# A change to a kernel

A Trainium2 kernel in Tile. Each change is traced through the code before it is run; then its result is given, and at the end why.

## The inputs

From the reference program:

~~~python
D_MODEL = 1024
BATCH = 1
SEQ = 1024
DEPTH = 1
DEC_BATCH = 8
DEC_SEQ = 1
PAST_LEN = 8192
PAGE_SIZE = 128
D_A = D_MODEL
CHUNK = 128
GW_A = 128
G_A = D_A // GW_A
D_B = D_MODEL
H_B = 16
BW_B = D_B // H_B
CONV_W = 4
C_RG = 8.0
EPS = 1e-6
SPLIT_SIZES = (D_A, D_A, D_A, D_B, D_B, D_MODEL, D_MODEL)
SPLIT_IDX = tuple(int(s) for s in np.cumsum(SPLIT_SIZES)[:-1])
D_IN = int(sum(SPLIT_SIZES))
kernel_name = "hybrid_gmlp_rglru_decoder_step"
_drawn_inputs = setup_inputs
def setup_inputs(seed: int = 0) -> dict:
    key = jax.random.key(seed)
    ks = jax.random.split(key, 24)
    f32 = jnp.float32
    n = lambda k, shape, s: jax.random.normal(k, shape, f32) * s
    a0 = jax.random.uniform(ks[19], (DEPTH, D_B), f32, 0.9, 0.999)
    p = a0 ** (1.0 / C_RG)
    lam = jnp.log(p) - jnp.log1p(-p)
    return {
        "x_prompt": n(ks[0], (BATCH, SEQ, D_MODEL), 1.0),
        "x_sample": n(ks[1], (DEC_BATCH, DEC_SEQ, D_MODEL), 1.0),
        "c_prompt": n(ks[2], (BATCH, D_MODEL), 1.0),
        "c_sample": n(ks[3], (DEC_BATCH, D_MODEL), 1.0),
        "state_rglru_h": n(ks[4], (DEPTH, DEC_BATCH, D_B), 0.5),
        "state_conv": n(ks[5], (DEPTH, DEC_BATCH, CONV_W - 1, D_B), 1.0),
        "w_ada": n(ks[6], (DEPTH, D_MODEL, 3 * D_MODEL), 0.5 * D_MODEL ** -0.5),
        "b_ada": n(ks[7], (DEPTH, 3 * D_MODEL), 0.01),
        "norm_g": 1.0 + n(ks[8], (DEPTH, D_MODEL), 0.05),
        "w_in": n(ks[9], (DEPTH, D_MODEL, D_IN), D_MODEL ** -0.5),
        "v_norm_g": 1.0 + n(ks[10], (DEPTH, D_A), 0.05),
        "w_s": n(ks[11], (DEPTH, G_A, CHUNK, CHUNK), CHUNK ** -0.5),
        "b_s": 1.0 + n(ks[12], (DEPTH, G_A, CHUNK), 0.1),
        "conv_w": n(ks[13], (DEPTH, CONV_W, D_B), CONV_W ** -0.5),
        "conv_b": n(ks[14], (DEPTH, D_B), 0.01),
        "w_rg_a": n(ks[15], (DEPTH, H_B, BW_B, BW_B), BW_B ** -0.5),
        "b_rg_a": n(ks[16], (DEPTH, D_B), 0.01),
        "w_rg_x": n(ks[17], (DEPTH, H_B, BW_B, BW_B), BW_B ** -0.5),
        "b_rg_x": n(ks[18], (DEPTH, D_B), 0.01),
        "lam": lam,
        "w_pa": n(ks[20], (DEPTH, D_A, D_MODEL), D_A ** -0.5),
        "w_pb": n(ks[21], (DEPTH, D_B, D_MODEL), D_B ** -0.5),
        "w_out": n(ks[22], (DEPTH, D_MODEL, D_MODEL), D_MODEL ** -0.5),
        "final_g": 1.0 + n(ks[23], (D_MODEL,), 0.05),
    }
def setup_inputs(seed=0):
    import zlib
    import numpy as np
    out = dict(_drawn_inputs(seed))
    spreads = {}
    factors = {'b_s': 4.782, 'b_rg_a': 31.678, 'b_rg_x': 8.0}
    for name, (base, spread) in spreads.items():
        noise = np.random.default_rng([zlib.crc32(name.encode()), seed]).standard_normal(out[name].shape)
        drawn = base * np.exp(spread * noise) if base else spread * noise
        out[name] = __import__('jax').numpy.asarray(drawn.astype(out[name].dtype))
    for name, factor in factors.items():
        out[name] = (out[name] * factor).astype(out[name].dtype)
    return out
~~~

## The kernel

This version passes the check below. Parts that the changes do not touch are left out, as marked.

~~~python
from contextlib import ExitStack
import concourse.bass as bass
import concourse.tile as tile
from concourse import mybir
from concourse.masks import make_identity
from concourse._compat import with_exitstack
F32 = mybir.dt.float32
F32R = mybir.dt.float32r
AF = mybir.ActivationFunctionType
ALU = mybir.AluOpType
P = 128
D = 1024
KT = D // P
NP = 1024
NS = 8
T = NP + NS
NT = NP // P
CH = T // 3
HD = 512
NF = 3
EPS = 1e-6
EVAC_PRIO = 400
C_RG = 8.0
NSLOT = 41
O_U, O_V, O_GA, O_XB, O_GB, O_ZA, O_ZB = (i * D for i in range(7))
V_SH, V_SC, V_NG, V_CB, V_BE, V_BO, V_LAM, V_CW, V_END = 0, 8, 16, 24, 32, 40, 48, 56, 88
@with_exitstack
def tile_hybrid_step(
    ctx: ExitStack,
    tc: tile.TileContext,
    x_prompt: bass.AP,
    x_sample: bass.AP,
    c_prompt: bass.AP,
# ... lines 34 to 57 left out
    conv_prompt: bass.AP,
    h_sample: bass.AP,
    conv_sample: bass.AP,
    chunk_v_sample: bass.AP,
):
    nc = tc.nc
    V, A, G, TE = nc.vector, nc.scalar, nc.gpsimd, nc.tensor
    const = ctx.enter_context(tc.tile_pool(name="const", bufs=1))
    slots = ctx.enter_context(tc.tile_pool(name="slots", bufs=NSLOT))
    wst = ctx.enter_context(tc.tile_pool(name="wst", bufs=2))
    sml = ctx.enter_context(tc.tile_pool(name="sml", bufs=2))
    psp = ctx.enter_context(tc.tile_pool(name="psp", bufs=8, space=bass.MemoryType.PSUM))
    drm = ctx.enter_context(tc.tile_pool(name="drm", bufs=1, space=bass.MemoryType.DRAM))
    win = w_in[0]
    wada = w_ada[0]
    def ctile(shape, name, dt=F32):
        return const.tile(shape, dt, tag=name, name=name)
    def slot(name, shape=None, dt=F32):
        t = slots.tile([P, T], dt, tag="s", name=name)
        if shape is None:
            return t[:, 0:T]
        n = 1
        for d in shape[1:]:
            n *= d
        v = t[:, 0:n]
        if len(shape) == 3:
            v = v.rearrange("p (a b) -> p a b", a=shape[1])
        elif len(shape) == 4:
            v = v.rearrange("p (a b c) -> p a b c", a=shape[1], b=shape[2])
        return v
    def bank(name):
        return psp.tile([P, HD], F32, tag="ps", name=name)
    def split(hi, lo, src):
        A.activation(hi, src, AF.Copy)
        V.tensor_tensor(lo, src, hi.bitcast(F32), ALU.subtract)
    last_w = [None]
    def load_raw(name, shape, parts):
        raw = wst.tile(shape, F32, tag="raw", name=f"raw_{name}", bufs=3)
        for dst, src in parts(raw):
            last_w[0] = nc.sync.dma_start(out=dst, in_=src).ins
        return raw
    def load_split(name, shape, parts):
        raw = load_raw(name, shape, parts)
        hi = wst.tile(shape, F32R, tag="hi", name=f"hi_{name}")
        lo = wst.tile(shape, F32R, tag="lo", name=f"lo_{name}")
        split(hi[:], lo[:], raw[:])
        return hi, lo
    def load_w(name, w2d, col):
        return load_split(
            name,
            [P, KT, P],
            lambda r: [(r[:], w2d[:, col : col + P].rearrange("(k p) n -> p k n", p=P))],
        )
    def product(name, w, xs):
        hi, lo = w
        for c in range(3):
            ps = bank(f"ps_{name}_{c}")
            sl = slice(c * CH, (c + 1) * CH)
            n = 0
            for k in range(KT):
                xh, xl = xs[k]
                for lhs, rhs in ((hi, xh), (hi, xl), (lo, xh)):
                    TE.matmul(
                        ps[:, :CH], lhs[:, k, :], rhs[:, sl], start=(n == 0), stop=(n == 3 * KT - 1)
                    )
# ... lines 123 to 127 left out
    G.memset(nhalf, -0.5)
    wup = bank("wup")
    def warm(n):
        for _ in range(n):
            TE.matmul(wup[:, 0:P], ident, ident, start=True, stop=True)
    pre_act = ctile([P, 2], "pre_act")
    A.activation(pre_act, nhalf, AF.Silu)
    def inv_rms(name, ss, rows, n):
        ms = sml.tile([P, 8], F32, tag="ms", name=f"ms_{name}", bufs=4)
        rs = sml.tile([P, 8], F32, tag="rs", name=f"rs_{name}", bufs=4)
        V.tensor_scalar(ms[:rows, :n], ss, 1.0 / D, EPS, ALU.mult, ALU.add)
        G.tensor_tensor(
            rs[:rows, :n], ms[:rows, :n], nhalf[:rows, 0:1].broadcast_to([rows, n]), ALU.pow
        )
        return rs[:rows, :n]
    crow = sml.tile([72, P], F32, tag="rows", name="crow")
    nc.sync.dma_start(out=crow[0:64, :], in_=c_sample.rearrange("b (k p) -> (b k) p", p=P))
    nc.sync.dma_start(out=crow[64:72, :], in_=c_prompt.rearrange("b (k p) -> (b k) p", p=P))
    def ada_parts(kt, half):
        rows = wada[half * HD : (half + 1) * HD]
        return lambda r: [
            (
                r[:, :, j * P : (j + 1) * P],
                rows[:, j * D + kt * P : j * D + (kt + 1) * P].rearrange("(k p) n -> p k n", p=P),
            )
            for j in range(2)
        ]
    def ada_raw(kt):
        out = []
        for q in range(2):
            raw = slot(f"raw_ada{kt}_{q}", [P, 4, 2 * P])
            for dst, src in ada_parts(kt, q)(raw):
                last_w[0] = nc.sync.dma_start(out=dst, in_=src).ins
            out.append(raw)
        return out
    def ada_split(kt, raws):
        out = []
        for q in range(2):
            hi = wst.tile([P, 4, 2 * P], F32R, tag="hi", name=f"hi_ada{kt}_{q}")
            lo = wst.tile([P, 4, 2 * P], F32R, tag="lo", name=f"lo_ada{kt}_{q}")
            split(hi[:], lo[:], raws[q][:])
            out.append((hi, lo))
        return out
    A.activation(crow, crow, AF.Silu)
    scp = ctile([P, KT, 42], "scp", F32R)
    scf = ctile([P, KT, 10], "scf")
    G.memset(scp[:].bitcast(F32), 0.0)
    psc = bank("psc")
    TE.transpose(psc[:, 0:72], crow, ident[0:72, 0:72])
    for dst, src in (
        (slice(0, 8), psc[:, 0:64].rearrange("p (b k) -> p k b", b=8)),
        (slice(8, 9), psc[:, 64:72].rearrange("p (k o) -> p k o", o=1)),
    ):
        V.tensor_copy(scf[:, :, dst], src)
        A.activation(scp[:, :, dst], src, AF.Copy)
        V.tensor_tensor(
            scp[:, :, dst.start + 32 : dst.stop + 32],
            src,
            scp[:, :, dst].bitcast(F32),
            ALU.subtract,
        )
    warm(14)
    junk = ctile([P, D], "junk", mybir.dt.bfloat16)
    def x_src(tt):
        return x_prompt[0, tt * P : (tt + 1) * P, :] if tt < NT else x_sample[:, 0, :]
    def x_tile(tt):
        rows = P if tt < NT else NS
        xt = slot(f"x{tt}", [P, D])
        nc.sync.dma_start(out=xt[:rows], in_=x_src(tt))
        ss = sml.tile([P, 1], F32, tag="ssx", name=f"ssx{tt}", bufs=4)
        A.activation(junk[:rows], xt[:rows], AF.Square, accum_out=ss[:rows])
        rs = inv_rms(f"x{tt}", ss[:rows], rows, 1)
        V.tensor_scalar(xt[:rows], xt[:rows], rs, None, ALU.mult)
        return xt
    vec = ctile([P, V_END], "vec")
    def vec_load(eng, parts):
        a = parts[0][0]
        e = parts[-1][0] + parts[-1][1].shape[0] // P
        vrow = sml.tile([e - a, P], F32, tag="rows", name=f"vrow{a}")
        for off, src in parts:
            if isinstance(src, tuple):
                c0 = src[2]
                with tc.issue_after(last_w[0]):
                    for q in range(2):
                        eng.dma_start(
                            out=vrow[off - a : off - a + KT, 64 * q : 64 * q + 64],
                            in_=src[q].rearrange("(k p) -> k p", p=P)[:, c0 : c0 + 64],
                        )
                continue
            n = src.shape[0] // P
            if eng is not G:
                with tc.issue_after(last_w[0]):
                    eng.dma_start(
                        out=vrow[off - a : off - a + n, :], in_=src.rearrange("(k p) -> k p", p=P)
                    )
                continue
            eng.dma_start(
                out=vrow[off - a : off - a + n, :], in_=src.rearrange("(k p) -> k p", p=P)
            )
        return vrow, a, e
    def vec_fin(vrow, a, e):
        ps = bank(f"vec{a}")
        TE.transpose(ps[:, 0 : e - a], vrow, ident[0 : e - a, 0 : e - a])
        A.activation(vec[:, a:e], ps[:, 0 : e - a], AF.Copy)
    vl0 = vec_load(G, [(V_SH, b_ada[0, 0 : 2 * D]), (V_NG, norm_g[0])])
    xts = {0: x_tile(0)}
    adar = {0: ada_raw(0)}
    for tt in (1, 2, 3):
        xts[tt] = x_tile(tt)
    sc1 = ctile([P, KT], "sc1")
    av = ctile([P, KT, 9], "av")
    sv = ctile([P, KT, 9], "sv")
    adaps = {}
    def ada_any(kt):
        if kt < NF:
            ada_full(kt, adar[kt])
        else:
            ada_mm(kt, ada_split(kt, adar[kt]))
    def ada_mm(kt, hl):
        ps = adaps[kt] = bank(f"ada{kt}")
        for kk in range(KT):
            hi, lo = hl[kk // 4]
            for j, w in enumerate((hi, lo)):
                TE.matmul(
                    ps[0:41, 0 : 2 * P],
                    scp[:, kk, 0:41],
                    w[:, kk % 4, :],
                    start=(kk == 0 and j == 0),
                    stop=(kk == KT - 1 and j == 1),
                )
    def ada_full(kt, raw):
        ps = adaps[kt] = bank(f"ada{kt}")
        for kk in range(KT):
            TE.matmul(
                ps[0:9, 0 : 2 * P],
                scf[:, kk, 0:9],
                raw[kk // 4][:, kk % 4, :],
                start=(kk == 0),
                stop=(kk == KT - 1),
            )
    def ada_fin(kt):
        ps = adaps[kt]
        at = sml.tile([9, 2, P], F32, tag="at", name=f"at{kt}")
        atv = at[:].rearrange("p j n -> p (j n)")
        if kt < NF:
            A.activation(atv, ps[0:9, 0 : 2 * P], AF.Copy)
        else:
            A.activation(atv, ps[32:41, 0 : 2 * P], AF.Copy)
            V.tensor_tensor(atv, ps[0:9, 0 : 2 * P], atv, ALU.add)
        p2 = ps[:, 2 * P : HD]
        for j in range(2):
            TE.transpose(p2[:, 16 * j : 16 * j + 9], at[:, j, :], ident[0:9, 0:9])
        V.tensor_scalar(sv[:, kt, :], p2[:, 0:9], vec[:, V_SH + kt : V_SH + kt + 1], None, ALU.add)
        V.tensor_scalar(
            av[:, kt, :],
            p2[:, 16:25],
            sc1[:, kt : kt + 1],
            vec[:, V_NG + kt : V_NG + kt + 1],
            ALU.add,
            ALU.mult,
        )
    h = [(slot(f"hh{k}", dt=F32R), slot(f"hl{k}", dt=F32R)) for k in range(KT)]
    def make_h(kt, t0, n=4):
        ps = bank(f"ht{kt}_{t0}")
        for j in range(n):
            TE.transpose(ps[:, j * P : (j + 1) * P], xts[t0 + j][:, kt * P : (kt + 1) * P], ident)
        hh, hl = h[kt]
        sl = slice(t0 * P, (t0 + n) * P)
        pv = ps[:, 0 : n * P]
        a8, s8 = av[:, kt, 8:9], sv[:, kt, 8:9]
        A.activation(hh[:, sl], pv, AF.Identity, bias=s8, scale=a8)
        V.tensor_scalar(pv, pv, a8, s8, ALU.mult, ALU.add)
        V.tensor_tensor(hl[:, sl], pv, hh[:, sl].bitcast(F32), ALU.subtract)
    def make_hs():
        ps = bank("hts")
        for kt in range(KT):
            TE.transpose(
                ps[:, kt * NS : (kt + 1) * NS],
                xts[NT][0:NS, kt * P : (kt + 1) * P],
                ident[0:NS, 0:NS],
            )
        pq = ps[:, 0 : KT * NS].rearrange("p (k b) -> p k b", k=KT)
        V.tensor_tensor(pq, pq, av[:, :, 0:8], ALU.mult)
        V.tensor_tensor(pq, pq, sv[:, :, 0:8], ALU.add)
        split(hsp[:, :, 0:8], hsp[:, :, 32:40], pq)
        for kt in range(KT):
            split(h[kt][0][:, NP:T], h[kt][1][:, NP:T], pq[:, kt])
    hsp = ctile([P, KT, 42], "hsp", F32R)
    G.memset(hsp[:].bitcast(F32), 0.0)
    wv = {}
    def wv_load(kt, half):
        c0 = O_V + half * HD
        raw = load_raw(
            f"wv{kt}_{half}",
            [P, HD],
            lambda r: [(r[:], win[kt * P : (kt + 1) * P, c0 : c0 + HD])],
        )
        hi, lo = slot(f"wvh{kt}_{half}", [P, HD], F32R), slot(f"wvl{kt}_{half}", [P, HD], F32R)
        split(hi[:], lo[:], raw[:])
        wv[kt, half] = (hi, lo)
    def tok_mm(ps, xhl, whl, k, rows, c0, sl):
        xh, xl = xhl
        wh, wl = whl
        for j, (a, b) in enumerate(((xh, wh), (xl, wh), (xh, wl))):
            TE.matmul(
                ps[0:rows, 0 : sl.stop - sl.start],
                a[:, c0 : c0 + rows],
                b[:, sl],
                start=(k == 0 and j == 0),
                stop=(k == KT - 1 and j == 2),
            )
    def packed_mm(ps, pk, whl, k, sl):
        for j, b in enumerate(whl):
            TE.matmul(
                ps[0:41, :],
                pk[:, k, 0:41],
                b[:, sl],
                start=(k == 0 and j == 0),
                stop=(k == KT - 1 and j == 1),
            )
    def unpack(dst, ps, n):
        A.activation(dst, ps[32 : 32 + n, :], AF.Copy)
        V.tensor_tensor(dst, ps[0:n, :], dst, ALU.add)
    h0s = slice(0, HD)
    wv_load(0, 0)
    adar[1] = ada_raw(1)
    for tt in (4, 5):
        xts[tt] = x_tile(tt)
    ada_full(0, adar[0])
    warm(14)
    with tc.high_priority():
        vec_fin(*vl0)
        V.tensor_scalar(sc1, vec[:, V_SC : V_SC + KT], 1.0, None, ALU.add)
        ada_fin(0)
    make_h(0, 0, 2)
    make_h(0, 2, 2)
    adar[2] = ada_raw(2)
    ada_any(1)
    vps = {tt: bank(f"v{tt}_0") for tt in range(6)}
    for kt in range(KT):
        if kt + 1 < KT:
            wv_load(kt + 1, 0)
        if kt == 0:
            for tt in (6, 7, 8):
                xts[tt] = x_tile(tt)
        if kt + 3 < KT:
            adar[kt + 3] = ada_raw(kt + 3)
        for tt in range(4):
            tok_mm(vps[tt], h[kt], wv[kt, 0], kt, P, tt * P, h0s)
        if kt == 0:
            with tc.high_priority():
                ada_fin(1)
            make_h(0, 4, 2)
        if kt + 1 < KT:
            make_h(kt + 1, 0)
        if kt + 2 < KT:
            ada_any(kt + 2)
        for tt in range(4, 6):
            tok_mm(vps[tt], h[kt], wv[kt, 0], kt, P, tt * P, h0s)
        if kt + 2 < KT:
            with tc.high_priority():
                ada_fin(kt + 2)
        if kt == 0:
            make_h(1, 4, 2)
        elif kt + 1 < KT:
            make_h(kt + 1, 4)
        if kt in (1, 2):
            make_h(kt - 1, 6, 2)
    make_hs()
    vl1 = vec_load(
        nc.sync,
        [
            (V_CB, conv_b[0]),
            (V_BE, (b_rg_a[0], b_rg_x[0], 0)),
            (V_BO, (b_rg_x[0], b_rg_a[0], 64)),
# ... lines 403 to 405 left out
    )
    vec_fin(*vl1)
    vg = {}
    ssv = ctile([P, NT, 2], "ssv")
    def v_evac(tt, half, ps):
        for j in range(4):
            g = half * 4 + j
            if g not in vg:
                vg[g] = slot(f"vg{g}", [P, NT, P])
            V.tensor_copy(vg[g][:, tt, :], ps[:, j * P : (j + 1) * P])
        A.activation(junk[:, 0:HD], ps, AF.Square, accum_out=ssv[:, tt, half : half + 1])
    vsr = slot("vsr", [P, D])[0:NS]
    def v_tile(tt, half):
        ps = bank(f"v{tt}_{half}")
        for k in range(KT):
            if tt < NT:
                tok_mm(ps, h[k], wv[k, half], k, P, tt * P, h0s)
            else:
                packed_mm(ps, hsp, wv[k, half], k, h0s)
        if tt < NT:
            v_evac(tt, half, ps)
        else:
            unpack(vsr[:, half * HD : (half + 1) * HD], ps, NS)
    for tt in range(6):
        v_evac(tt, 0, vps[tt])
    for k in range(4):
        wv_load(k, 1)
    v_tile(6, 0)
    for k in range(4, KT):
        wv_load(k, 1)
    v_tile(7, 0)
    v_tile(8, 0)
    v_tile(8, 1)
    vss = ctile([P, 1], "vss")
    A.activation(junk[:NS], vsr, AF.Square, accum_out=vss[:NS])
    rvs = inv_rms("vs", vss[:NS], NS, 1)
    vgb = slot("vgb", [P, D])[0:NS]
    with tc.issue_after(last_w[0]):
        nc.sync.dma_start(out=vgb, in_=v_norm_g[0].partition_broadcast(NS))
    V.scalar_tensor_tensor(vsr, vsr, rvs, vgb, ALU.mult, ALU.mult)
    nc.sync.dma_start(out=chunk_v_sample[0, :, 0, :], in_=vsr)
    wsr = slot("wsr", [P, KT, P])
    bsb = slot("bsb", [P, D])
    with tc.issue_after(last_w[0]):
        nc.sync.dma_start(out=wsr, in_=w_s[0].rearrange("g t s -> t g s"))
        nc.sync.dma_start(out=bsb, in_=b_s[0].rearrange("g t -> (g t)").partition_broadcast(P))
    vgr = sml.tile([KT, P], F32, tag="rows", name="vgr")
    with tc.issue_after(last_w[0]):
        nc.sync.dma_start(out=vgr, in_=v_norm_g[0].rearrange("(k p) -> k p", p=P))
    vst = ctile([P, KT, NS], "vst")
    vgc = ctile([P, KT], "vgc")
    w00 = ctile([P, KT], "w00")
    wsq = []
    def spatial_consts():
        ones1 = sml.tile([1, P], F32, tag="rows", name="ones1")
        G.memset(ones1, 1.0)
        pst = bank("pst")
        TE.matmul(pst[:, 80 : 80 + KT], ones1, wsr[0:1, :, 0], start=True, stop=True)
        for k in range(KT):
            TE.transpose(
                pst[:, k * NS : (k + 1) * NS], vsr[0:NS, k * P : (k + 1) * P], ident[0:NS, 0:NS]
            )
        TE.transpose(pst[:, 64 : 64 + KT], vgr, ident[0:KT, 0:KT])
        A.activation(w00, pst[:, 80 : 80 + KT], AF.Copy)
        A.activation(vst, pst[:, 0:64].rearrange("p (k b) -> p k b", k=KT), AF.Copy)
        A.activation(vgc, pst[:, 64 : 64 + KT], AF.Copy)
        G.affine_select(
            out=wsr,
            in_=wsr,
            pattern=[[0, KT], [-1, P]],
            compare_op=ALU.is_ge,
            fill=0.0,
            base=0,
            channel_multiplier=1,
        )
        for half in range(2):
            wsb = slot(f"wsb{half}", [P, 4, 2 * P], F32R).rearrange("p g (a t) -> p g a t", a=2)
            wsq.append(wsb)
            ps = bank(f"wst{half}")
            for j in range(4):
                TE.transpose(ps[:, j * P : (j + 1) * P], wsr[:, half * 4 + j, :], ident)
            split(wsb[:, :, 0, :], wsb[:, :, 1, :], ps[:, :].rearrange("p (g t) -> p g t", g=4))
    for tt in range(NT):
        v_tile(tt, 1)
        if tt == 2:
            spatial_consts()
    ssv1 = ctile([P, NT], "ssv1")
    V.tensor_tensor(ssv1, ssv[:, :, 0], ssv[:, :, 1], ALU.add)
    rsv = ctile([P, NT], "rsv")
    V.tensor_copy(rsv, inv_rms("v", ssv1[:], P, NT))
    vn = {}
    ya, yb, mg = [], [], []
    sas, sbs, xbs, scan_out = {}, {}, {}, {}
    t1s, conv_out = {}, {}
    mad = [drm.tile([P, T], F32, tag=f"mad{m}", name=f"mad{m}") for m in range(KT)]
    ofm = ctile([P, 20, KT], "ofm")
    def v_norm(g):
        vnh, vnl = slot(f"vnh{g}", [P, NT, P], F32R), slot(f"vnl{g}", [P, NT, P], F32R)
        V.tensor_tensor(
            vg[g][:],
            vg[g][:],
            rsv[:].rearrange("p (j o) -> p j o", o=1).broadcast_to([P, NT, P]),
            ALU.mult,
        )
        split(vnh[:], vnl[:], vg[g][:])
        vn[g] = (vnh, vnl)
    def do_ga(g, w):
        t1 = t1s[g] = slot(f"t1_{g}")
        for ps, sl in product(f"ga{g}", w, h):
            A.activation(t1[:, sl], ps, AF.Silu)
    def do_u(g, w):
        t1 = t1s[g]
        for ps, sl in product(f"u{g}", w, h):
            V.tensor_tensor(t1[:, sl], ps, t1[:, sl], ALU.mult)
    def do_sp(g, w):
# ... lines 521 to 525 left out
        for pr in range(4):
            ps = bank(f"sp{g}_{pr}")
            for j in range(2):
                n = pr * 2 + j
                c0 = j * 2 * P
                TE.matmul(ps[:, c0 : c0 + 2 * P], vnh[:, n, :], wcat, start=True, stop=False)
                TE.matmul(
                    ps[:, c0 + P : c0 + 2 * P], vnl[:, n, :], wsb[:, 0, :], start=False, stop=True
                )
            pv = ps[:, :].rearrange("p (j a t) -> p j a t", j=2, a=2)
            tv = t3[:, pr * 2 * P : (pr + 1) * 2 * P].rearrange("p (j t) -> p j t", j=2)
            bv = (
# ... lines 538 to 540 left out
            )
            V.scalar_tensor_tensor(tv, pv[:, :, 1, :], vgc[:, g : g + 1], bv, ALU.mult, ALU.add)
            V.scalar_tensor_tensor(tv, pv[:, :, 0, :], vgc[:, g : g + 1], tv, ALU.mult, ALU.add)
        V.scalar_tensor_tensor(
            t3[:, NP:T],
            vst[:, g, :],
            w00[:, g : g + 1],
            bsb[:, g * P : g * P + 1].broadcast_to([P, NS]),
            ALU.mult,
            ALU.add,
        )
        V.tensor_tensor(t3[:], t3[:], t1[:], ALU.mult)
        yh, yl = slot(f"yah{g}", dt=F32R), slot(f"yal{g}", dt=F32R)
        split(yh[:], yl[:], t3[:])
        ya.append((yh, yl))
        if g + 1 < KT:
            v_norm(g + 1)
    mark = {}
    def do_za(m, w):
        sa = sas[m] = slot(f"sa{m}")
        for ps, sl in product(f"za{m}", w, h):
            mark["act"] = A.activation(sa[:, sl], ps, AF.Sigmoid).ins
    def do_pa(m, w):
        sa = sas[m]
        for ps, sl in product(f"pa{m}", w, ya):
            V.tensor_tensor(sa[:, sl], ps, sa[:, sl], ALU.mult)
        nc.sync.dma_start(out=mad[m], in_=sa)
    def col(off, i):
        return vec[:, off + i : off + i + 1]
    crg = ctile([P, KT], "crg")
    ncrg = ctile([P, KT], "ncrg")
    pre = ctile([P, KT, NS], "pre")
    sth = ctile([P, 256], "sth")
    h0v = sth[:, 0:64].rearrange("p (b k) -> p k b", b=NS)
    bd = []
    def do_rgconsts(_, w):
        strow = sml.tile([64, P], F32, tag="rows", name="strow")
        srow = [sml.tile([96, P], F32, tag="rows", name=f"srow{j}") for j in range(2)]
        scv = state_conv[0].rearrange("b w (k p) -> (b w k) p", p=P)
        with tc.issue_after(last_w[0]):
            nc.sync.dma_start(
                out=strow, in_=state_rglru_h[0].rearrange("b (k p) -> (b k) p", p=P)
            )
            for j in range(2):
                nc.sync.dma_start(out=srow[j], in_=scv[j * 96 : (j + 1) * 96, :])
            nc.sync.dma_start(out=conv_sample[0, :, 0:2, :], in_=state_conv[0, :, 1:3, :])
        pss = bank("pss")
        TE.transpose(pss[:, 0:64], strow, ident[0:64, 0:64])
        for j in range(2):
            TE.transpose(pss[:, 64 + 96 * j : 160 + 96 * j], srow[j], ident[0:96, 0:96])
        A.activation(sth, pss[:, 0:256], AF.Copy)
        stv = sth[:, 64:256].rearrange("p (b w k) -> p w k b", b=NS, w=3)
        for i in range(KT):
            V.tensor_scalar(
                pre[:, i, :], stv[:, 0, i, :], col(V_CW, i), col(V_CB, i), ALU.mult, ALU.add
            )
            for k in (1, 2):
                V.scalar_tensor_tensor(
# ... lines 599 to 602 left out
                    ALU.mult,
                    ALU.add,
                )
        lamv = vec[:, V_LAM : V_LAM + KT]
        le = ctile([P, KT], "le")
        with tc.issue_after(mark["act"]):
            A.activation(le, lamv, AF.Abs)
            A.activation(le, le, AF.Exp, scale=-1.0)
        l1 = ctile([P, KT], "l1")
        V.tensor_scalar(l1, le, 2.0, None, ALU.add)
        V.reciprocal(l1, l1)
        V.tensor_tensor(l1, l1, le, ALU.mult)
        l2 = ctile([P, KT], "l2")
        V.tensor_tensor(l2, l1, l1, ALU.mult)
        l3 = ctile([P, KT], "l3")
        V.tensor_scalar(l3, l2, 1.0 / 15, 1.0 / 13, ALU.mult, ALU.add)
        for n in (11, 9, 7, 5, 3, 1):
            V.tensor_tensor(l3, l3, l2, ALU.mult)
            V.tensor_scalar(l3, l3, 1.0 / n, None, ALU.add)
        V.tensor_tensor(l3, l3, l1, ALU.mult)
        V.tensor_scalar(l3, l3, 2.0, None, ALU.mult)
        V.tensor_scalar(l2, lamv, -1.0, 0.0, ALU.mult, ALU.max)
        V.tensor_tensor(l3, l3, l2, ALU.add)
        V.tensor_scalar(crg, l3, C_RG, None, ALU.mult)
        V.tensor_scalar(ncrg, l3, -C_RG, None, ALU.mult)
        for q in range(2):
            rgw = slot(f"rgw{q}", [P, 4, 4, 64])
            with tc.issue_after(last_w[0]):
                for wr, order in ((w_rg_a, (0, 3)), (w_rg_x, (1, 2))):
                    wv4 = wr[0, 8 * q : 8 * q + 8].rearrange("(i hh) p j -> hh p i j", hh=2)
                    for hd, c in enumerate(order):
                        for r in (0, 64):
                            nc.sync.dma_start(out=rgw[r : r + 64, :, c, :], in_=wv4[hd])
            bd.append(rgw)
        bdt = slot("bdt", [P, 4, 2 * P], F32R)
        bd.append([bdt[:, j, :].rearrange("p (g n) -> p g n", g=2) for j in range(4)])
    def do_xb(i, w):
        xx = slot(f"xb{i}", [P, NP + 3])
        G.memset(xx[:, 0:3], 0.0)
        for ps, sl in product(f"xb{i}", w, h):
            n = min(sl.stop, NP) - sl.start
            with tc.high_priority(offset=EVAC_PRIO):
                A.activation(xx[:, sl.start + 3 : sl.start + 3 + n], ps[:, 0:n], AF.Copy)
                if n < CH:
                    A.activation(ofm[:, 12:20, i], ps[:, n:CH], AF.Copy)
        xbs[i] = xx
# ... lines 649 to 661 left out
        for xt, r, q in ((xe, slice(0, 64), slice(64, P)), (xo, slice(64, P), slice(0, 64))):
# ... lines 663 to 665 left out
        raw = bd[i // 4][:, i % 4].rearrange("p (g a) j -> p g (a j)", g=2)
# ... lines 667 to 694 left out
        A.activation(th, r, AF.Tanh, scale=crg[:, i : i + 1])
# ... lines 696 to 709 left out
        for c, (ps, sl) in enumerate(product(f"gb{i}", w, h)):
# ... lines 711 to 720 left out
    def y_rnn(i, after):
        gr = scan_out[i, "g"]
        V.tensor_tensor(gr[:], gr[:], scan_out[i][:], ALU.mult)
        yh, yl = slot(f"ybh{i}", dt=F32R), slot(f"ybl{i}", dt=F32R)
        split(yh[:], yl[:], gr[:])
        yb.append((yh, yl))
    def do_zb(m, w):
        sb = sbs[m] = slot(f"sb{m}")
        for ps, sl in product(f"zb{m}", w, h):
            A.activation(sb[:, sl], ps, AF.Copy if m < 2 else AF.Sigmoid)
        if m == 1:
            with tc.issue_after(mark["act"]):
                for q in range(2):
                    A.activation(sbs[q], sbs[q], AF.Sigmoid)
    def do_states(_, w):
        pso = [bank(f"pso{j}") for j in range(2)]
        orow = [sml.tile([96, P], F32, tag="rows", name=f"orow{j}") for j in range(2)]
# ... lines 738 to 741 left out
        for dst, a, n in (
            (h_prompt[0].rearrange("b (k p) -> (b k) p", p=P), 0, 8),
            (conv_prompt[0, 0].rearrange("w (k p) -> (w k) p", p=P), 8, 24),
            (h_sample[0].rearrange("b (k p) -> (b k) p", p=P), 32, 64),
        ):
# ... lines 747 to 754 left out
    def do_gate(k, w):
# ... lines 756 to 766 left out
        if k == KT - 1:
            gsm = gts["s"] = slot("gsm", [P, D])[0:9]
            gbc = gts["p"] = slot("gbc", [P, D])
            grow = drm.tile([1, D], F32, tag="grow", name="grow")
# ... lines 771 to 777 left out
    def do_pb(m, w):
        ma = slot(f"ma{m}")
        with tc.issue_after(last_w[0]):
            nc.sync.dma_start(out=ma, in_=mad[m])
        sb = sbs[m]
        mh, ml = slot(f"mgh{m}", dt=F32R), slot(f"mgl{m}", dt=F32R)
        for ps, sl in product(f"pb{m}", w, yb):
            V.tensor_tensor(sb[:, sl], ps, sb[:, sl], ALU.mult)
            V.tensor_tensor(sb[:, sl], sb[:, sl], ma[:, sl], ALU.add)
            split(mh[:, sl], ml[:, sl], sb[:, sl])
        split(hsp[:, m, 0:8], hsp[:, m, 32:40], sb[:, NP:T])
        mg.append((mh, ml))
# ... lines 790 to 810 left out
    def fetch():
        if not todo:
            return
        kind, i = todo.pop(0)
        if kind == "gate":
            ready[kind, i] = load_split(
                f"gate{i}", [P, D], lambda r: [(r[:], wada[i * P : (i + 1) * P, 2 * D : 3 * D])]
            )
        else:
            w2d, off = wsrc[kind]
            ready[kind, i] = load_w(f"{kind}{i}", w2d, off + i * P)
    wo = {}
    def wo_load(k):
        raw = load_raw(f"wo{k}", [P, D], lambda r: [(r[:], w_out[0][k * P : (k + 1) * P, :])])
        hi, lo = slot(f"woh{k}", [P, D], F32R), slot(f"wol{k}", [P, D], F32R)
        split(hi[:], lo[:], raw[:])
        wo[k] = (hi, lo)
# ... lines 828 to 848 left out
    def y_dst(tt):
        return y_prompt[0, tt * P : (tt + 1) * P, :] if tt < NT else y_sample[:, 0, :]
    def halves(step):
        return [slice(c, c + step) for c in range(0, D, step)]
    xr, ssq = {}, {}
    def residual(tt, ps, sl, n):
        rows = P if tt < NT else NS
        if tt not in xr:
# ... lines 857 to 859 left out
            ssq[tt] = sml.tile([P, 4], F32, tag="sso", name=f"sso{tt}", bufs=4)
# ... lines 861 to 872 left out
    def finish(tt, n):
        rows = P if tt < NT else NS
        ss = ssq[tt]
        for j in range(1, n):
            V.tensor_tensor(ss[0:rows, 0:1], ss[0:rows, 0:1], ss[0:rows, j : j + 1], ALU.add)
        rs = inv_rms(f"o{tt}", ss[0:rows, 0:1], rows, 1)
        V.tensor_scalar(xr[tt][:, 0:HD], xr[tt][:, 0:HD], rs, None, ALU.mult)
        A.activation(xr[tt][:, HD:D], xr[tt][:, HD:D], AF.Copy, scale=rs)
        for sl in halves(HD):
            nc.sync.dma_start(out=y_dst(tt)[:, sl], in_=xr[tt][:, sl])
# ... lines 883 to 886 left out
        for tt, half in first:
            tok_mm(po[tt, half], mg[k], wo[k], k, P, tt * P, hs[half])
    for tt, half in first:
# ... lines 890 to 894 left out
    for tt in (8, 4, 5, 6, 7):
        parts = hs if tt != 7 else [slice(0, HD), slice(HD, HD + 256), slice(HD + 256, D)]
        for n, sl in enumerate(parts):
# ... lines 898 to 905 left out
_INS = [
# ... lines 907 to 910 left out
_OUTS = [
# ... lines 912 to 914 left out
def kernel(**inputs):
# ... lines 916 to 919 left out
    arrays, args = {}, []
    for name in _INS:
        a = np.ascontiguousarray(inputs[name])
        arrays[f"in_{name}_dram"] = a
        args.append(
            nc.dram_tensor(
# ... lines 926 to 928 left out
    for i, shape in enumerate(_OUTS):
        args.append(nc.dram_tensor(f"out_{i}_dram", shape, F32, kind="ExternalOutput").ap())
# ... lines 931 to 935 left out
~~~

## The check

Each version is built for the chip and then run in the instruction-level simulator with its race detector on. The run must end, and the outputs must be finite and agree with the reference within bounds. A version can fail by a data race, a semaphore race, a deadlock, NaN or inf, wrong values, a read of memory that it has not written, or a refusal by the build. The simulator fills memory that was never written with NaN and refuses most reads of bytes that still belong to an earlier tile. Tile gives a tile its slot at its first write; tiles of one tag take their slots in the order in which the code first writes them, while other ready work may be reordered; a deadlock over slots is found when the kernel is built.

## Change 1, to the kernel above

~~~diff
--- before.py
+++ after.py
@@ -17,13 +17,22 @@
 NT = NP // P
 CH = T // 3
 HD = 512
-NF = 3
+NF = 2
 EPS = 1e-6
 EVAC_PRIO = 400
 C_RG = 8.0
 NSLOT = 41
 O_U, O_V, O_GA, O_XB, O_GB, O_ZA, O_ZB = (i * D for i in range(7))
 V_SH, V_SC, V_NG, V_CB, V_BE, V_BO, V_LAM, V_CW, V_END = 0, 8, 16, 24, 32, 40, 48, 56, 88
+class InOrder:
+    def __init__(self, tc, eng, on):
+        self.tc, self.eng, self.on = tc, eng, on
+    def __getattr__(self, name):
+        f = getattr(self.eng, name)
+        def call(*args, **kwargs):
+            ins = f(*args, **kwargs)
+            return self.tc.keep_in_program_order(ins) if self.on[0] else ins
+        return call
 @with_exitstack
 def tile_hybrid_step(
     ctx: ExitStack,
@@ -61,7 +70,9 @@
     chunk_v_sample: bass.AP,
 ):
     nc = tc.nc
-    V, A, G, TE = nc.vector, nc.scalar, nc.gpsimd, nc.tensor
+    in_order = [False]
+    V, A, TE = (InOrder(tc, e, in_order) for e in (nc.vector, nc.scalar, nc.tensor))
+    G = nc.gpsimd
     const = ctx.enter_context(tc.tile_pool(name="const", bufs=1))
     slots = ctx.enter_context(tc.tile_pool(name="slots", bufs=NSLOT))
     wst = ctx.enter_context(tc.tile_pool(name="wst", bufs=2))
@@ -155,50 +166,47 @@
     def ada_raw(kt):
         out = []
         for q in range(2):
-            raw = slot(f"raw_ada{kt}_{q}", [P, 4, 2 * P])
+            if kt < 7:
+                raw = slot(f"raw_ada{kt}_{q}", [P, 4, 2 * P])
+            else:
+                raw = wst.tile([P, 4, 2 * P], F32, tag="raw", name=f"raw_ada{kt}_{q}", bufs=3)
             for dst, src in ada_parts(kt, q)(raw):
                 last_w[0] = nc.sync.dma_start(out=dst, in_=src).ins
             out.append(raw)
         return out
-    def ada_split(kt, raws):
-        out = []
-        for q in range(2):
-            hi = wst.tile([P, 4, 2 * P], F32R, tag="hi", name=f"hi_ada{kt}_{q}")
-            lo = wst.tile([P, 4, 2 * P], F32R, tag="lo", name=f"lo_ada{kt}_{q}")
-            split(hi[:], lo[:], raws[q][:])
-            out.append((hi, lo))
-        return out
+    adas = {}
+    def ada_split(kt, q):
+        hi = wst.tile([P, 4, 2 * P], F32R, tag="hi", name=f"hi_ada{kt}_{q}")
+        lo = wst.tile([P, 4, 2 * P], F32R, tag="lo", name=f"lo_ada{kt}_{q}")
+        split(hi[:], lo[:], adar[kt][q][:])
+        adas[kt, q] = (hi, lo)
+    in_order[0] = True
     A.activation(crow, crow, AF.Silu)
     scp = ctile([P, KT, 42], "scp", F32R)
     scf = ctile([P, KT, 10], "scf")
     G.memset(scp[:].bitcast(F32), 0.0)
     psc = bank("psc")
     TE.transpose(psc[:, 0:72], crow, ident[0:72, 0:72])
-    for dst, src in (
-        (slice(0, 8), psc[:, 0:64].rearrange("p (b k) -> p k b", b=8)),
-        (slice(8, 9), psc[:, 64:72].rearrange("p (k o) -> p k o", o=1)),
-    ):
-        V.tensor_copy(scf[:, :, dst], src)
-        A.activation(scp[:, :, dst], src, AF.Copy)
-        V.tensor_tensor(
-            scp[:, :, dst.start + 32 : dst.stop + 32],
-            src,
-            scp[:, :, dst].bitcast(F32),
-            ALU.subtract,
-        )
-    warm(14)
+    pscv = psc[:, 0:72].rearrange("p (b k) -> p k b", b=9)
+    V.tensor_copy(scf[:, :, 0:9], pscv)
+    A.activation(scp[:, :, 0:9], pscv, AF.Copy)
+    V.tensor_tensor(scp[:, :, 32:41], pscv, scp[:, :, 0:9].bitcast(F32), ALU.subtract)
+    warm(3)
     junk = ctile([P, D], "junk", mybir.dt.bfloat16)
     def x_src(tt):
         return x_prompt[0, tt * P : (tt + 1) * P, :] if tt < NT else x_sample[:, 0, :]
-    def x_tile(tt):
+    xts = {}
+    def x_load(tt):
+        xt = xts[tt] = slot(f"x{tt}", [P, D])[0 : P if tt < NT else NS]
+        last_w[0] = nc.sync.dma_start(out=xt, in_=x_src(tt)).ins
+    xrs = {}
+    def x_rms(tt):
         rows = P if tt < NT else NS
-        xt = slot(f"x{tt}", [P, D])
-        nc.sync.dma_start(out=xt[:rows], in_=x_src(tt))
         ss = sml.tile([P, 1], F32, tag="ssx", name=f"ssx{tt}", bufs=4)
-        A.activation(junk[:rows], xt[:rows], AF.Square, accum_out=ss[:rows])
-        rs = inv_rms(f"x{tt}", ss[:rows], rows, 1)
-        V.tensor_scalar(xt[:rows], xt[:rows], rs, None, ALU.mult)
-        return xt
+        A.activation(junk[:rows], xts[tt], AF.Square, accum_out=ss[:rows])
+        xrs[tt] = inv_rms(f"x{tt}", ss[:rows], rows, 1)
+    def x_scale(tt, eng):
+        eng.tensor_scalar(xts[tt], xts[tt], xrs[tt], None, ALU.mult)
     vec = ctile([P, V_END], "vec")
     def vec_load(eng, parts):
         a = parts[0][0]
@@ -230,50 +238,62 @@
         TE.transpose(ps[:, 0 : e - a], vrow, ident[0 : e - a, 0 : e - a])
         A.activation(vec[:, a:e], ps[:, 0 : e - a], AF.Copy)
     vl0 = vec_load(G, [(V_SH, b_ada[0, 0 : 2 * D]), (V_NG, norm_g[0])])
-    xts = {0: x_tile(0)}
     adar = {0: ada_raw(0)}
-    for tt in (1, 2, 3):
-        xts[tt] = x_tile(tt)
+    x_load(0)
+    wvr = {}
+    def wv_raw(kt):
+        raw = wvr[kt] = wst.tile([P, 2, HD], F32, tag="raw", name=f"raw_wv{kt}", bufs=3)
+        for half in range(2):
+            c0 = O_V + half * HD
+            last_w[0] = nc.sync.dma_start(
+                out=raw[:, half], in_=win[kt * P : (kt + 1) * P, c0 : c0 + HD]
+            ).ins
+    wv_raw(0)
+    x_load(1)
+    adar[1] = ada_raw(1)
+    wv_raw(1)
+    x_load(2)
+    adar[2] = ada_raw(2)
     sc1 = ctile([P, KT], "sc1")
     av = ctile([P, KT, 9], "av")
     sv = ctile([P, KT, 9], "sv")
     adaps = {}
-    def ada_any(kt):
-        if kt < NF:
-            ada_full(kt, adar[kt])
-        else:
-            ada_mm(kt, ada_split(kt, adar[kt]))
-    def ada_mm(kt, hl):
-        ps = adaps[kt] = bank(f"ada{kt}")
-        for kk in range(KT):
-            hi, lo = hl[kk // 4]
-            for j, w in enumerate((hi, lo)):
+    def ada_mm(kt, q):
+        if q == 0:
+            adaps[kt] = bank(f"ada{kt}")
+        ps = adaps[kt]
+        for k in range(4):
+            for j, w in enumerate(adas[kt, q]):
                 TE.matmul(
                     ps[0:41, 0 : 2 * P],
-                    scp[:, kk, 0:41],
-                    w[:, kk % 4, :],
-                    start=(kk == 0 and j == 0),
-                    stop=(kk == KT - 1 and j == 1),
+                    scp[:, 4 * q + k, 0:41],
+                    w[:, k, :],
+                    start=(q == 0 and k == 0 and j == 0),
+                    stop=(q == 1 and k == 3 and j == 1),
                 )
-    def ada_full(kt, raw):
-        ps = adaps[kt] = bank(f"ada{kt}")
-        for kk in range(KT):
+    def ada_full(kt, q):
+        if q == 0:
+            adaps[kt] = bank(f"ada{kt}")
+        for k in range(4):
             TE.matmul(
-                ps[0:9, 0 : 2 * P],
-                scf[:, kk, 0:9],
-                raw[kk // 4][:, kk % 4, :],
-                start=(kk == 0),
-                stop=(kk == KT - 1),
-            )
-    def ada_fin(kt):
+                adaps[kt][0:9, 0 : 2 * P],
+                scf[:, 4 * q + k, 0:9],
+                adar[kt][q][:, k, :],
+                start=(q == 0 and k == 0),
+                stop=(q == 1 and k == 3),
+            )
+    ats = {}
+    def ada_at(kt):
         ps = adaps[kt]
-        at = sml.tile([9, 2, P], F32, tag="at", name=f"at{kt}")
+        at = ats[kt] = sml.tile([9, 2, P], F32, tag="at", name=f"at{kt}")
         atv = at[:].rearrange("p j n -> p (j n)")
         if kt < NF:
             A.activation(atv, ps[0:9, 0 : 2 * P], AF.Copy)
         else:
             A.activation(atv, ps[32:41, 0 : 2 * P], AF.Copy)
             V.tensor_tensor(atv, ps[0:9, 0 : 2 * P], atv, ALU.add)
+    def ada_ss(kt):
+        ps, at = adaps[kt], ats[kt]
         p2 = ps[:, 2 * P : HD]
         for j in range(2):
             TE.transpose(p2[:, 16 * j : 16 * j + 9], at[:, j, :], ident[0:9, 0:9])
@@ -286,24 +306,31 @@
             ALU.add,
             ALU.mult,
         )
-    h = [(slot(f"hh{k}", dt=F32R), slot(f"hl{k}", dt=F32R)) for k in range(KT)]
-    def make_h(kt, t0, n=4):
+    h = {}
+    def make_ht(kt, t0, n):
         ps = bank(f"ht{kt}_{t0}")
         for j in range(n):
             TE.transpose(ps[:, j * P : (j + 1) * P], xts[t0 + j][:, kt * P : (kt + 1) * P], ident)
+        return ps, kt, t0, n
+    def put_h(ps, kt, t0, n):
+        if kt not in h:
+            h[kt] = slot(f"hh{kt}", dt=F32R), slot(f"hl{kt}", dt=F32R)
         hh, hl = h[kt]
         sl = slice(t0 * P, (t0 + n) * P)
         pv = ps[:, 0 : n * P]
         a8, s8 = av[:, kt, 8:9], sv[:, kt, 8:9]
         A.activation(hh[:, sl], pv, AF.Identity, bias=s8, scale=a8)
-        V.tensor_scalar(pv, pv, a8, s8, ALU.mult, ALU.add)
-        V.tensor_tensor(hl[:, sl], pv, hh[:, sl].bitcast(F32), ALU.subtract)
+        hf = hl[:, sl].bitcast(F32)
+        V.tensor_scalar(hf, pv, a8, s8, ALU.mult, ALU.add)
+        V.tensor_tensor(hl[:, sl], hf, hh[:, sl].bitcast(F32), ALU.subtract)
+    def make_h(kt, t0, n):
+        put_h(*make_ht(kt, t0, n))
     def make_hs():
         ps = bank("hts")
         for kt in range(KT):
             TE.transpose(
                 ps[:, kt * NS : (kt + 1) * NS],
-                xts[NT][0:NS, kt * P : (kt + 1) * P],
+                xts[NT][:, kt * P : (kt + 1) * P],
                 ident[0:NS, 0:NS],
             )
         pq = ps[:, 0 : KT * NS].rearrange("p (k b) -> p k b", k=KT)
@@ -315,20 +342,20 @@
     hsp = ctile([P, KT, 42], "hsp", F32R)
     G.memset(hsp[:].bitcast(F32), 0.0)
     wv = {}
-    def wv_load(kt, half):
-        c0 = O_V + half * HD
-        raw = load_raw(
-            f"wv{kt}_{half}",
-            [P, HD],
-            lambda r: [(r[:], win[kt * P : (kt + 1) * P, c0 : c0 + HD])],
-        )
-        hi, lo = slot(f"wvh{kt}_{half}", [P, HD], F32R), slot(f"wvl{kt}_{half}", [P, HD], F32R)
-        split(hi[:], lo[:], raw[:])
-        wv[kt, half] = (hi, lo)
+    def wv_hi(kt, half):
+        t = slot(f"wv{kt}_{half}", [P, 2, HD], F32R)
+        wv[kt, half] = (t[:, 0], t[:, 1])
+        return t[:, 0], wvr[kt][:, half]
+    def wv_lo(kt, half):
+        hi, lo = wv[kt, half]
+        V.tensor_tensor(lo, wvr[kt][:, half], hi.bitcast(F32), ALU.subtract)
+    def wv_split(kt, half):
+        A.activation(*wv_hi(kt, half), AF.Copy)
+        wv_lo(kt, half)
     def tok_mm(ps, xhl, whl, k, rows, c0, sl):
         xh, xl = xhl
         wh, wl = whl
-        for j, (a, b) in enumerate(((xh, wh), (xl, wh), (xh, wl))):
+        for j, (a, b) in enumerate(((xh, wh), (xh, wl), (xl, wh))):
             TE.matmul(
                 ps[0:rows, 0 : sl.stop - sl.start],
                 a[:, c0 : c0 + rows],
@@ -349,51 +376,109 @@
         A.activation(dst, ps[32 : 32 + n, :], AF.Copy)
         V.tensor_tensor(dst, ps[0:n, :], dst, ALU.add)
     h0s = slice(0, HD)
-    wv_load(0, 0)
-    adar[1] = ada_raw(1)
-    for tt in (4, 5):
-        xts[tt] = x_tile(tt)
-    ada_full(0, adar[0])
-    warm(14)
-    with tc.high_priority():
-        vec_fin(*vl0)
-        V.tensor_scalar(sc1, vec[:, V_SC : V_SC + KT], 1.0, None, ALU.add)
-        ada_fin(0)
-    make_h(0, 0, 2)
-    make_h(0, 2, 2)
-    adar[2] = ada_raw(2)
-    ada_any(1)
-    vps = {tt: bank(f"v{tt}_0") for tt in range(6)}
-    for kt in range(KT):
-        if kt + 1 < KT:
-            wv_load(kt + 1, 0)
-        if kt == 0:
-            for tt in (6, 7, 8):
-                xts[tt] = x_tile(tt)
-        if kt + 3 < KT:
-            adar[kt + 3] = ada_raw(kt + 3)
-        for tt in range(4):
-            tok_mm(vps[tt], h[kt], wv[kt, 0], kt, P, tt * P, h0s)
-        if kt == 0:
-            with tc.high_priority():
-                ada_fin(1)
-            make_h(0, 4, 2)
-        if kt + 1 < KT:
-            make_h(kt + 1, 0)
-        if kt + 2 < KT:
-            ada_any(kt + 2)
-        for tt in range(4, 6):
-            tok_mm(vps[tt], h[kt], wv[kt, 0], kt, P, tt * P, h0s)
-        if kt + 2 < KT:
-            with tc.high_priority():
-                ada_fin(kt + 2)
-        if kt == 0:
-            make_h(1, 4, 2)
-        elif kt + 1 < KT:
-            make_h(kt + 1, 4)
-        if kt in (1, 2):
-            make_h(kt - 1, 6, 2)
-    make_hs()
+    vps = {}
+    def v_mm(kt, tts, half):
+        for tt in tts:
+            if (tt, half) not in vps:
+                vps[tt, half] = bank(f"v{tt}_{half}")
+            tok_mm(vps[tt, half], h[kt], wv[kt, half], kt, P, tt * P, h0s)
+    ada_full(0, 0)
+    vec_fin(*vl0)
+    V.tensor_scalar(sc1, vec[:, V_SC : V_SC + KT], 1.0, None, ALU.add)
+    ada_full(0, 1)
+    x_rms(0)
+    A.activation(*wv_hi(0, 0), AF.Copy)
+    ada_at(0)
+    x_scale(0, V)
+    warm(3)
+    ada_ss(0)
+    wv_lo(0, 0)
+    A.activation(*wv_hi(0, 1), AF.Copy)
+    hts = make_ht(0, 0, 1)
+    put_h(*hts)
+    wv_lo(0, 1)
+    x_rms(1)
+    v_mm(0, (0,), 0)
+    x_scale(1, V)
+    v_mm(0, (0,), 1)
+    ada_full(1, 0)
+    ada_full(1, 1)
+    make_h(0, 1, 1)
+    ada_at(1)
+    wv_split(1, 0)
+    x_rms(2)
+    v_mm(0, (1,), 0)
+    ada_ss(1)
+    hts = make_ht(1, 0, 2)
+    v_mm(0, (1,), 1)
+    put_h(*hts)
+    wv_split(1, 1)
+    wv_raw(2)
+    adar[3] = ada_raw(3)
+    wv_raw(3)
+    adar[4] = ada_raw(4)
+    x_load(3)
+    warm(0)
+    ada_split(2, 0)
+    x_scale(2, V)
+    v_mm(1, (0, 1), 0)
+    ada_split(2, 1)
+    ada_mm(2, 0)
+    hts = make_ht(0, 2, 1)
+    v_mm(1, (0, 1), 1)
+    put_h(*hts)
+    ada_mm(2, 1)
+    make_h(1, 2, 1)
+    ada_at(2)
+    v_mm(0, (2,), 0)
+    wv_split(2, 0)
+    v_mm(0, (2,), 1)
+    ada_ss(2)
+    hts = make_ht(2, 0, 3)
+    put_h(*hts)
+    wv_split(2, 1)
+    v_mm(1, (2,), 0)
+    ada_split(3, 0)
+    v_mm(1, (2,), 1)
+    ada_split(3, 1)
+    for kt in range(2, KT):
+        nx = kt + 1 < KT
+        if kt == 2:
+            v_mm(kt, (0, 1, 2), 0)
+        if nx:
+            ada_mm(kt + 1, 0)
+            if kt + 2 < KT:
+                ada_split(kt + 2, 0)
+            ada_mm(kt + 1, 1)
+            ada_at(kt + 1)
+            if kt + 2 < KT:
+                ada_split(kt + 2, 1)
+        if kt == 2:
+            v_mm(kt, (0,), 1)
+        else:
+            v_mm(kt, (0, 1, 2), 0)
+        if nx:
+            ada_ss(kt + 1)
+            hts = make_ht(kt + 1, 0, 3)
+            put_h(*hts)
+            wv_split(kt + 1, 0)
+            wv_split(kt + 1, 1)
+            if kt + 2 < KT:
+                wv_raw(kt + 2)
+            if kt + 3 < KT:
+                adar[kt + 3] = ada_raw(kt + 3)
+            if kt + 2 < 8:
+                x_load(kt + 2)
+        v_mm(kt, (1, 2) if kt == 2 else (0, 1, 2), 1)
+        if 3 <= kt < 7:
+            x_rms(kt)
+            x_scale(kt, G)
+    in_order[0] = False
+    x_load(8)
+    x_rms(8)
+    x_scale(8, G)
+    x_rms(7)
+    x_scale(7, G)
     vl1 = vec_load(
         nc.sync,
         [
@@ -426,13 +511,20 @@
             v_evac(tt, half, ps)
         else:
             unpack(vsr[:, half * HD : (half + 1) * HD], ps, NS)
-    for tt in range(6):
-        v_evac(tt, 0, vps[tt])
-    for k in range(4):
-        wv_load(k, 1)
-    v_tile(6, 0)
-    for k in range(4, KT):
-        wv_load(k, 1)
+    make_h(0, 3, 4)
+    make_h(1, 3, 4)
+    for tt in range(3):
+        v_evac(tt, 0, vps[tt, 0])
+    for kt in range(KT):
+        if 0 < kt < KT - 1:
+            make_h(kt + 1, 3, 4)
+        v_mm(kt, (3, 4, 5, 6), 0)
+        make_h(kt, 7, 1)
+    make_hs()
+    for tt in range(3, 7):
+        v_evac(tt, 0, vps[tt, 0])
+    for tt in range(3):
+        v_evac(tt, 1, vps[tt, 1])
     v_tile(7, 0)
     v_tile(8, 0)
     v_tile(8, 1)
@@ -485,9 +577,9 @@
             for j in range(4):
                 TE.transpose(ps[:, j * P : (j + 1) * P], wsr[:, half * 4 + j, :], ident)
             split(wsb[:, :, 0, :], wsb[:, :, 1, :], ps[:, :].rearrange("p (g t) -> p g t", g=4))
-    for tt in range(NT):
+    for tt in range(3, NT):
         v_tile(tt, 1)
-        if tt == 2:
+        if tt == 4:
             spatial_consts()
     ssv1 = ctile([P, NT], "ssv1")
     V.tensor_tensor(ssv1, ssv[:, :, 0], ssv[:, :, 1], ALU.add)
~~~

### Trace

**Step 1. The diff in order.**
- `NF = 2`: ada column 2 moves from the full-fp32 path to the split path.
- `InOrder` wraps V, A and TE; G stays bare. `keep_in_program_order` applies while `in_order[0]` is true.
- `ada_raw`: kt 0..6 take two tags-"s" slots each; kt 7 takes two "raw" buffers. `ada_split` becomes per-half and fills `adas`.
- The `psc` evacuation is merged into one 9-column view. `warm` counts change.
- `x_tile` is split into `x_load`, `x_rms` and `x_scale`. The prologue loads are reordered; `wv_raw` puts both halves in one "raw" tile.
- `ada_mm`, `ada_full`, `ada_at` and `ada_ss` split the old functions. `h` becomes lazy. `put_h` uses `hl` as scratch instead of PSUM.
- `wv_hi` and `wv_lo`: hi and lo of one (kt, half) share one slot.
- New main loop: six accumulator banks for tokens 0..2 times two halves.
- After the loop: x8, vec, tokens 3..6 half 0, then evacuations. The last loop starts at token tile 3. `NSLOT = 41` and `bufs=8` stay.

**Step 2. The merged `psc` view.** Is the 9th column group the prompt row? `psc[:, 0:72].rearrange("p (b k) -> p k b", b=9)` gives b=8 columns 64..71, exactly the old `(k o)` part. `scp` columns 0..8 and 32..40 are written, and 9..31 are zero from the memset, so the 41-column operand is fully written. Closed.

**Step 3. `NF = 2` and the ada calls.** kt 0 and 1 use `ada_full`, reading `adar[kt][q]`. kt 2 calls `ada_split(2, 0/1)` before `ada_mm(2, 0/1)`. In the loop, kt=2 does `ada_mm(3, ..)` after `ada_split(3, ..)` and splits 4; kt=6 does `ada_mm(7, ..)` with 7 split at kt=5. `ada_at` chooses rows 32..40 for kt >= 2, which matches. Start is set only at q=0, k=0, j=0. Nothing here fails.

**Step 4. `put_h` scratch.** `V.tensor_scalar(hf, pv, ...)` writes `hl`, then `V.tensor_tensor(hl, hf, hh...)` overwrites it in place after A wrote `hh`. The bytes are the same tile, so Tile orders it, and both SBUF inputs start at partition 0. This also frees PSUM earlier. Legal.

**Step 5. The "raw" ring of 3.** First writes: wv0, wv1, wv2, wv3, then wv4 (kt=2), wv5 (kt=3), wv6, ada7_0, ada7_1 (kt=4), wv7 (kt=5). ada7 needs the buffers of wv4 and wv5, split at kt=2 (before loop trip 3: `wv_split(kt + 1, ..)`, so wv4 at kt=3 and wv5 at kt=4), both ahead. wv7 needs one free buffer: ada7_0 and ada7_1 are split earlier in kt=5, and wv6 just before `wv_raw(7)`, all ahead. No cycle in this tag.

**Step 6. Banks in the main loop.** The order begins psc, wup, ada0, vec0, ht0_0, v0_0, v0_1, ada1. The last effective warm is `warm(3)` before `ada_ss(0)`, so wup is free later. From v2_1 on, six accumulators are held, plus one ada and one ht bank: 8 of 8. ada(kt+1) is freed by `ada_ss`, ht by `put_h`, both before the next first write of that kind. It fits.

**Step 7. Slots in the main loop.** Question: does 41 hold? Each `wv{kt}_{half}` is one slot (2·512 = 1024 columns out of 1032). At kt=5 after wv6 and h6: wv 14, h 14, x0..x7 8 = 36; ada6 was split at kt=4 and is free. At kt=6: h7 and wv7 bring 16 + 16 + 8 = 40. At kt=3: wv 10, h 10, x0..x5 6, ada5 and ada6 4 = 30. The loop fits. x0..x2 are last read by `make_ht(7, 0, 3)` at kt=6 and then go.

**Step 8. Slots after the loop.** Question: does the set after the loop still fit? Live then:
- h: 16, read by `product(..., h)` much later.
- wv: 16. `wv[kt, 0]` is still read by `v_mm(kt, (3, 4, 5, 6), 0)`, `v_tile(7, 0)` and `v_tile(8, 0)`; `wv[kt, 1]` by `v_tile(8, 1)` and the last loop.
- x3..x6: 4, read by `make_h(kt + 1, 3, 4)` up to kt=6, that is h7.
- x7: 1, read up to `make_h(7, 7, 1)`. x8: 1, loaded before and read by `make_hs`.

That is 38, leaving 3. The next new tiles of the tag are written by `for tt in range(3): v_evac(tt, 0, vps[tt, 0])`, whose body makes `vg[g] = slot(f"vg{g}", [P, NT, P])` for g = 0, 1, 2, 3. Four are needed; vg0, vg1 and vg2 get the three free slots and vg3 is the 42nd.

**Step 9. Can vg3 get a slot later?** A release must come from x3..x8, wv or h. The earliest is x3..x6, after the transposes of `make_h(7, 3, 4)`, at kt=6 of the new loop. `make_h` is called for kt+1 = 2..7 only inside that loop, after `v_mm(0, (3, 4, 5, 6), 0)`.

Banks then: v0_0, v1_0, v2_0, v0_1, v1_1, v2_1 hold six. The vec bank, ht0_3 and ht1_3 come and go in the other two. Then first writes in code order are v3_0, v4_0, v5_0, v6_0, ht0_7, ht2_3 and so on up to ht7_3. v3_0 and v4_0 take the last two banks. v5_0 needs one of the six back.

The bank of v0_0 returns after its `v_evac`, which includes `V.tensor_copy(vg[3][:, 0, :], ps[:, 3 * P : 4 * P])`. v1_0 and v2_0 also copy into vg3. The half-1 banks are evacuated into vg4..vg7, whose first writes follow vg3 in tag order. The banks v3_0 and v4_0 are held until they have all eight kt terms and an evacuation, again into vg3.

So vg3 waits for ht7_3, ht7_3 follows v5_0 in bank order, and v5_0 waits for vg3. `in_order[0]` is already False, but reordering cannot change the order of first writes within a tag.

**Step 10. Is any of the 38 avoidable?** Could x8 be loaded after the vg tiles? Its first write, `x_load(8)`, precedes `v_evac` in code, so it takes its slot first. Could wv1 tiles be free? `v_tile(tt, 1)` for tt 3..7 reads all of them. Could h be smaller? `put_h` creates two slots for every kt, 0..7. The sum stands. Compare the old code: all x were consumed by then, 16 + 16 + 4 = 36, and the later half-1 weights could wait without blocking the reads of half 0.

**Step 11. The rest, briefly.** x_rms covers 0..2 before the loop, 3..6 in it, 8 and 7 after; every x is scaled before its transposes. `G.tensor_scalar` has SBUF operands only, as the Trainium skill's PSUM page requires of GpSimd. `vps` keys are `(tt, half)` and match all reads. `tc.keep_in_program_order` is not printed, and the verdict does not rest on it. The partly left-out lines (do_sp, do_chain, gate and others) lie after this place.

**Step 12. Weighing.** One fault was found: 42 slots wanted of 41, in a cycle with the eight PSUM banks. It follows from counts and code order, on every schedule. The builder should report it as a slot deadlock before any simulation, ahead of any value fault. The forecast is a deadlock at `vg3` and `v5_0`.

Verdict before the run: it deadlocks (chance of passing: 6 in 100).

### Result

The version deadlocked.

~~~text
DeadlockException: Deadlock detected!
Tile hi_ga1_1464 (needed by I-1466, InstActivation from kernel.py::33) is waiting for a slot of tag 'hi' of pool 'wst' (bufs=2); all of that tag's slots are held by hi_ga0_1368, hi_u0_1374.
Tile vg3_806 (needed by I-807, InstTensorCopy from kernel.py::33) is waiting for a slot of tag 's' of pool 'slots' (bufs=41); all of that tag's slots are held by hh0_173, hh1_234, hh2_332, hh3_402, hh4_475, hh5_558, hh6_641, hh7_710, hl0_174, hl1_235, hl2_333, hl3_403, hl4_476, hl5_559, hl6_642, hl7_711, vg0_800, vg1_802, vg2_804, wv0_0_156, wv0_1_169, wv1_0_210, wv1_1_239, wv2_0_317, wv2_1_337, wv3_0_407, wv3_1_410, wv4_0_480, wv4_1_483, wv5_0_563, wv5_1_566, wv6_0_646, wv6_1_649, wv7_0_715, wv7_1_718, x3_260, x4_422, x5_495, x6_578, x7_655, x8_755.
Tile raw_u2_1795 (needed by I-1796, InstDMACopy from kernel.py::108) is waiting for a slot of tag 'raw' of pool 'wst' (bufs=3); all of that tag's slots are held by raw_ga1_1462, raw_ga2_1671, raw_u1_1586.
Tile v5_0_827 (needed by I-828, InstMatmult from kernel.py::33) is waiting for a slot of tag 'ps' of pool 'psp' (bufs=8); all of that tag's slots are held by v0_0_185, v0_1_190, v1_0_219, v1_1_230, v2_0_313, v2_1_320, v3_0_819, v4_0_823.
If the tiles on a line above must be live at the same time, raise bufs= for their tag or give some of them another tag.
  line 1023, in kernel: with tile.TileContext(nc) as tc:
~~~

## Trying a fix

Steps 8 to 10 found this: `vg3_806` lacks a slot because `x8_755` is among the 41 holders, and `v5_0_827` waits in turn. The repair must let `vg0` to `vg3` precede `x8`, whose transposes come only in `make_hs`; moving three calls supplies that.

~~~diff
--- before.py
+++ after.py
@@ -475,7 +475,4 @@
             x_scale(kt, G)
     in_order[0] = False
-    x_load(8)
-    x_rms(8)
-    x_scale(8, G)
     x_rms(7)
     x_scale(7, G)
@@ -521,4 +518,7 @@
         v_mm(kt, (3, 4, 5, 6), 0)
         make_h(kt, 7, 1)
+    x_load(8)
+    x_rms(8)
+    x_scale(8, G)
     make_hs()
     for tt in range(3, 7):
~~~

At `vg3` the count becomes 37 + 4 = 41, so the first evacuations can return three banks. `x8` then takes a slot from x3..x6 after `ht7_3`. With h 16, wv 16, vg 8, the last slot passes from `x8` to `vsr`: exactly 41. Banks peak at seven accumulators plus one transpose. The margin is zero, and a value fault or race hidden by the deadlock remains possible, but the printed order shows none. Chance of passing: 85 in 100.

The patched version was refused by the build.

~~~text
DOES NOT COMPILE: [INTERNAL_ERROR] [NCC_INLA001] Unhandled exception with message: === BIR verification failed ===
Reason: Instruction output is consumed by FP32r matmult I-188 but is not rounded to FP32r
Instruction: I-176
Opcode: TensorScalarPtr
Instruction Source: (TensorScalarPtr: I-176)Source Kernel "kernel:"File "kernel.py",line 33
Output index: 0
Argument AP:
Access Pattern: [[1032,128],[1,128]]
Offset: 0
Memory Location: {hl0_174}@SB<0,153664>(128x4128)#Internal DebugInfo: <hl0_174||[128, 1032]>
[cut]
~~~

### A second try, on top of the first

The slot deadlock is gone; the build now refuses a fault that it hid. The message, cut at its end, says `I-176`, a `TensorScalarPtr`, writes 128 columns of `hl0_174` unrounded while FP32r matmult `I-188` consumes that tile. This is `put_h` for `make_ht(0, 0, 1)`: `hf = hl[:, sl].bitcast(F32)` makes the `V.tensor_scalar` output plain F32 in an F32R tile. The later rounded overwrite of the same bytes does not excuse that writer, so Step 4's "Legal" is wrong. The affine result needs full-precision scratch outside `hl`; writing it as F32R would round it before the subtraction. The transpose's bank `pv` already holds its input and costs no new tile. The other F32 views written into F32R tiles are the memsets of `scp` and `hsp`, unchanged from the passing kernel.

~~~diff
--- before.py
+++ after.py
@@ -321,7 +321,6 @@
         a8, s8 = av[:, kt, 8:9], sv[:, kt, 8:9]
         A.activation(hh[:, sl], pv, AF.Identity, bias=s8, scale=a8)
-        hf = hl[:, sl].bitcast(F32)
-        V.tensor_scalar(hf, pv, a8, s8, ALU.mult, ALU.add)
-        V.tensor_tensor(hl[:, sl], hf, hh[:, sl].bitcast(F32), ALU.subtract)
+        V.tensor_scalar(pv, pv, a8, s8, ALU.mult, ALU.add)
+        V.tensor_tensor(hl[:, sl], pv, hh[:, sl].bitcast(F32), ALU.subtract)
     def make_h(kt, t0, n):
         put_h(*make_ht(kt, t0, n))
~~~

Every write to `hl` is then an F32R output of the subtraction or of `split`. The scratch is 4-byte PSUM, and `A.activation` reads `pv` ahead of the overwrite in code order, so Tile keeps them apart. Each ht bank is held one instruction longer but still ends in `put_h`, before the next first write of that kind, so the bank count is unchanged. A race or value fault may still show in the first simulated run. Chance of passing: 86 in 100.

The patched version passed the check.

The run confirms both patches together; the patched version was not run on a chip. The patch cures both faults. It restores the PSUM scratch in `put_h`, giving up that part of the change and the earlier release of each ht bank, and x8 now loads after the token loop. A separate F32 scratch tile was another place to mend. The first try's "must" is too strong: calling `make_hs` before the first evacuations would also release x8 ahead of `vg3`; that was not run. The second cause's "The other F32 views" holds for the printed lines only.

## Why change 1 failed

The deciding rule of the deadlock, that tiles of one tag are first written in code order, comes from the check's text. Before change 1 every x tile, x8 included, was read, in code order, before any vg tile was written. The waits on tags "hi" and "raw" were downstream: they vanished with the first patch, which left those tags alone.

The build's verification supplies the rule of the second fault: an instruction whose output an FP32r matmult consumes has to round that output to FP32r. A later rounded write over the same bytes does not satisfy it. Not every write through an F32 view is refused: the zero memsets of `scp` and `hsp`, which FP32r matmults read too, pass. Before change 1 `put_h`'s predecessor, `make_h`, kept the unrounded product in `pv`, so `hl` received only rounded results.

On a chip. The build stops while the instructions are being ordered, so no program exists and nothing reaches a chip.

The trace in hindsight. The forecast of a deadlock was right. Steps 8 and 9 decided it and hold, and neither rests on left-out lines.

Step 4 is false in "Legal": the in-place F32 scratch in `hl` was refused by the build once the deadlock was gone. Its order of accesses was sound, but it did not ask about rounding. Step 12 therefore counted one fault where there were two.

Step 5 is false in "split at kt=2": `wv_split(kt + 1, ...)` splits wv4 at kt=3 and wv5 at kt=4, as its own parenthesis says.

Step 7 is false in "ada5 and ada6 4 = 30": `ada_split(kt + 2, ...)` has read ada5 early in trip kt=3, before ada6 is loaded, so the count is 10 + 10 + 6 + 2 = 28. That does not change the finding.

Step 1 is false in "tokens 3..6 half 0, then evacuations": the half-0 evacuations of tokens 0..2 come before that loop, as Step 8 says. Step 11 is too wide in "lie after this place": lines 34 to 57, 123 to 127 and 403 to 405 are left out and come before it. The message's list of holders agrees with Step 8's count all the same.

To carry over. When a change puts the first writes of new tiles ahead of the last reads of older tiles of the same tag, list every live tile of the shared tag at the first new write, add the new ones, and follow what each release waits for into the PSUM tag. Here `x_load(8)` ahead of the evacuations made 42 of 41. When a change reuses an F32R tile as scratch, check that each arithmetic result written into a part that an FP32r matmult reads is rounded, even one that is overwritten later.
